# A change to a kernel

A Trainium2 kernel in Tile. Each change is traced through the code before it is run; then its result is given, and at the end why.

## The inputs

From the reference program:

~~~python
D_MODEL = 1024
BATCH = 1
SEQ = 1024
DEPTH = 1
DN_HEADS = 8
DN_HEAD_DIM = 128
DN_W = DN_HEADS * DN_HEAD_DIM
DN_CONV = 4
DN_CHUNK = 64
NSA_HEADS = 16
NSA_GROUPS = 4
NSA_REP = NSA_HEADS // NSA_GROUPS
NSA_HEAD_DIM = 64
NSA_W = NSA_HEADS * NSA_HEAD_DIM
NSA_KV_W = NSA_GROUPS * NSA_HEAD_DIM
CMP_LEN = 32
CMP_STRIDE = 16
CMP_HIDDEN = 2 * NSA_HEAD_DIM
SLC_LEN = 64
SLC_TOPK = 8
WINDOW = 256
ATT_QBLK = 128
SLC_QBLK = 64
D_FF = 4 * D_MODEL
IN_WIDTH = 4 * DN_W + 2 * DN_HEADS + NSA_W + 6 * NSA_KV_W + 3 * NSA_HEADS + 2 * D_MODEL
EPS = 1e-6
NEG = -1e30
FORCE = 1e9
kernel_name = "hybrid_gdn_nsa_parallel_block"
_drawn_inputs = setup_inputs
def setup_inputs(seed: int = 0) -> dict:
    key = jax.random.key(seed)
    ks = jax.random.split(key, 24)
    f32 = jnp.float32
    L = DEPTH
    def nrm(k, shape, scale):
        return jax.random.normal(k, shape, f32) * scale
    def gain(k, n):
        return 1.0 + 0.02 * jax.random.normal(k, (L, n), f32)
    dt = jnp.exp(jax.random.uniform(ks[4], (L, DN_HEADS), f32, math.log(1e-3), math.log(1e-1)))
    flat = CMP_LEN * NSA_HEAD_DIM
    return {
        "x": nrm(ks[0], (BATCH, SEQ, D_MODEL), 1.0),
        "norm_mix": gain(ks[1], D_MODEL),
        "w_in": nrm(ks[2], (L, D_MODEL, IN_WIDTH), D_MODEL ** -0.5),
        "dn_conv": nrm(ks[3], (L, DN_CONV, 3 * DN_W), DN_CONV ** -0.5),
        "dn_a_log": jnp.log(jax.random.uniform(ks[5], (L, DN_HEADS), f32, 1.0, 16.0)),
        "dn_dt_bias": dt + jnp.log(-jnp.expm1(-dt)),
        "dn_out_norm": gain(ks[6], DN_HEAD_DIM),
        "nsa_q_norm": gain(ks[7], NSA_HEAD_DIM),
        "nsa_k_norm_cmp": gain(ks[8], NSA_HEAD_DIM),
        "nsa_k_norm_slc": gain(ks[9], NSA_HEAD_DIM),
        "nsa_k_norm_win": gain(ks[10], NSA_HEAD_DIM),
        "cmp_pos_k": nrm(ks[11], (L, CMP_LEN, NSA_HEAD_DIM), 0.1),
        "cmp_w1_k": nrm(ks[12], (L, flat, CMP_HIDDEN), flat ** -0.5),
        "cmp_w2_k": nrm(ks[13], (L, CMP_HIDDEN, NSA_HEAD_DIM), CMP_HIDDEN ** -0.5),
        "cmp_pos_v": nrm(ks[14], (L, CMP_LEN, NSA_HEAD_DIM), 0.1),
        "cmp_w1_v": nrm(ks[15], (L, flat, CMP_HIDDEN), flat ** -0.5),
        "cmp_w2_v": nrm(ks[16], (L, CMP_HIDDEN, NSA_HEAD_DIM), CMP_HIDDEN ** -0.5),
        "w_proj_dn": nrm(ks[17], (L, DN_W, D_MODEL), DN_W ** -0.5),
        "w_proj_nsa": nrm(ks[18], (L, NSA_W, D_MODEL), NSA_W ** -0.5),
        "w_out": nrm(ks[19], (L, D_MODEL, D_MODEL), D_MODEL ** -0.5),
        "norm_mlp": gain(ks[20], D_MODEL),
        "w_up": nrm(ks[21], (L, D_MODEL, D_FF), D_MODEL ** -0.5),
        "w_down": nrm(ks[22], (L, D_FF, D_MODEL), D_FF ** -0.5),
    }
def setup_inputs(seed=0):
    import zlib
    import numpy as np
    out = dict(_drawn_inputs(seed))
    spreads = {}
    factors = {'norm_mix': 4.202,
     'dn_out_norm': 8.0,
     'nsa_q_norm': 8.0,
     'nsa_k_norm_cmp': 107.304,
     'nsa_k_norm_slc': 24.492,
     'nsa_k_norm_win': 25.612,
     'cmp_pos_k': 8.0,
     'cmp_pos_v': 26.704,
     'norm_mlp': 12.792}
    for name, (base, spread) in spreads.items():
        noise = np.random.default_rng([zlib.crc32(name.encode()), seed]).standard_normal(out[name].shape)
        drawn = base * np.exp(spread * noise) if base else spread * noise
        out[name] = __import__('jax').numpy.asarray(drawn.astype(out[name].dtype))
    for name, factor in factors.items():
        out[name] = (out[name] * factor).astype(out[name].dtype)
    return out
~~~

## The kernel

This version passes the check below. Parts that the changes do not touch are left out, as marked.

~~~python
from contextlib import ExitStack
from types import SimpleNamespace
import numpy as np
import concourse.bass as bass
import concourse.tile as tile
from concourse import mybir
from concourse._compat import with_exitstack
F32 = mybir.dt.float32
F32R = mybir.dt.float32r
BF16 = mybir.dt.bfloat16
AF = mybir.ActivationFunctionType
OP = mybir.AluOpType
AX = mybir.AxisListType
PSUM = bass.MemoryType.PSUM
DRAM = bass.MemoryType.DRAM
S = 1024
D = 1024
NT = 8
# ... lines 19 to 32 left out
def constants():
# ... lines 34 to 61 left out
    bt = pos // 64
    forced = (j == 0) | (j == bt)
    okm = ((j <= bt) & ~forced).astype(f).reshape(128, 128)
    addm = np.where(forced, 1e9, np.where(j <= bt, 0.0, -1e30)).astype(f).reshape(128, 128)
    def far(pos):
        v = np.stack([-f(slope(h)) * (pos - 512).astype(f) for h in range(16)]).reshape(4, 4, -1)
        out = []
        for _ in range(3):
            hi = (v.view(np.uint32) & np.uint32(0xFFFFF000)).view(f)
            out.append(hi)
# ... lines 72 to 87 left out
    for i, names in enumerate(CONST):
# ... lines 89 to 92 left out
        packs.append(np.ascontiguousarray(np.concatenate([parts[k] for k in names], axis=1)))
    return packs, at, kx, kcc
def prep(I):
    f = np.float32
    I = {k: np.asarray(v, dtype=f) for k, v in I.items()}
# ... lines 98 to 110 left out
    cst, _, kx, kcc = constants()
# ... lines 112 to 115 left out
    for n in ("k", "v"):
        cw1.append(I["cmp_w1_" + n][0].reshape(4, 4, 128, 128).transpose(0, 2, 1, 3))
        cpos.append(I["cmp_pos_" + n][0].reshape(16, 128).T)
    cw1, cpos = np.stack(cw1), np.stack(cpos)
    cw2 = np.stack([I[n][0] for n in ("cmp_w2_k", "cmp_w2_v")])
    wd = I["w_down"][0].reshape(32, 128, 2, 512).transpose(0, 2, 1, 3)
    return dict(
        x=con(I["x"][0].T.reshape(8, 128, 1024)), w_dn=units(dn, 32), w_gt=units(gt, 16), w_sm=units(sm, 1)[0], w_cp=units(w[:, 5136:5648], 4), w_nb=con(nb),
        w_pd=units(I["w_proj_dn"][0], 8), w_pn=units(pn, 8), w_o=units(I["w_out"][0], 8), w_u=units(I["w_up"][0], 32),
        w_d=con(wd), cols=con(cols), rows=con(rows), cw1=con(cw1), cpos=con(cpos), cw2=con(cw2),
        cst0=cst[0], cst1=cst[1], cst2=cst[2], kx=kx, kcc=kcc)
@with_exitstack
def body(ctx: ExitStack, tc: tile.TileContext, A, out):
    nc = tc.nc
    V, SC, GP, PE, SY = nc.vector, nc.scalar, nc.gpsimd, nc.tensor, nc.sync
    _, AT, _, _ = constants()
    PL, stacks = SimpleNamespace(), {}
    def pool(n, bufs=1, side="left", **kw):
        stacks[n] = ExitStack()
        setattr(PL, n, stacks[n].enter_context(tc.tile_pool(name=n, bufs=bufs, side=side, **kw)))
    def bank(n, bufs):
        pool(n, bufs, space=PSUM)
    def shut(*names):
        for n in names:
            stacks.pop(n).close()
    cp = ctx.enter_context(tc.tile_pool(name="consts", bufs=1))
    wp = ctx.enter_context(tc.tile_pool(name="wp", bufs=1))
    pool("cq")
    dr = ctx.enter_context(tc.tile_pool(name="scratch", bufs=1, space=DRAM))
    def f(ap):
        return ap.bitcast(F32) if ap.dtype == F32R else ap
    def act(o, i, fn=AF.Copy, **kw):
        return SC.activation(o, i, fn, **kw)
    def mm(o, l, r, start, stop):
        return PE.matmul(o, l, r, start=start, stop=stop, skip_group_check=True)
    def dup(ap, n):
        p = ap.shape[0]
        return ap.rearrange("p (n d) -> p n d", n=n).unsqueeze(2).to_broadcast([p, n, 2, 64])
    def split(src, hi, lo):
        act(hi, src)
        V.tensor_tensor(lo, src, f(hi), OP.subtract)
    def gemm(ps, ks):
        n = len(ks)
        for i, (lh, ll, rh, rl) in enumerate(ks):
            mm(ps, lh, rh, i == 0, False)
            mm(ps, lh, rl, False, False)
            mm(ps, ll, rh, False, i == n - 1)
    cst = {}
    def load_consts(pool, i):
        n = f"cst{i}"
        cst[i] = pool.tile([128, A[n].shape[1]], F32, name=n, bufs=1)
        SY.dma_start(cst[i], A[n])
    def K(n):
        i, o, w = AT[n]
        return cst[i][:, o:o + w]
    bank("ga", 1)
    bank("gb", 1)
    for n in "tsc":
        bank("p" + n, 2)
    pool("hp", side="right")
    pool("pb", side="right")
    pool("pa")
    xs = []
    sm_raw = PL.pa.tile([128, 8, 64], F32, name="smr")
    SY.dma_start(sm_raw, A["w_sm"])
    cols = cp.tile([128, A["cols"].shape[1]], F32, name="cols")
    SY.dma_start(cols, A["cols"])
    for half in range(2):
        for k in range(8):
            xs.append(PL.pa.tile([128, 512], F32, name=f"x{half}{k}"))
            SY.dma_start(xs[-1], A["x"][k, :, half * 512:(half + 1) * 512])
        if half == 0:
            load_consts(cp, 0)
            cp_raw = [wp.tile([128, 4, 128], F32, name="wr", bufs=3) for _ in range(2)]
            for i in range(2):
                SY.dma_start(cp_raw[i], A["w_cp"][0][:, 4 * i:4 * i + 4])
    ident = K("ident")
    rows = cp.tile([128, A["rows"].shape[1]], F32, name="rows")
    SY.dma_start(rows, A["rows"][0].partition_broadcast(128))
    mhalf = cp.tile([128, 64], F32, name="mhalf")
    GP.memset(mhalf, -0.5)
    def rsqrt(o, ss, scale, eps):
# ... lines 198 to 209 stand in the diff
        mm(p, K("ones"), flat(d), True, True)
        return p
    gcd = dr.tile([8, 1024], F32, name="gcd")
    ond = dr.tile([8, 128, 1024], F32, name="ond")
    odd = dr.tile([8, 128, 1024], F32, name="odd")
    mxd = dr.tile([8, 128, 1024], F32, name="mxd")
# ... lines 216 to 222 stand in the diff
    def parts(wr, w=128):
        wh = wp.tile([128, 4, w], F32R, name="wh", bufs=WB)
        wl = wp.tile([128, 4, w], F32R, name="wl", bufs=WB)
        act(wh, wr)
        V.tensor_tensor(wl, wr, f(wh), OP.subtract)
        return [(wh[:, k], wl[:, k]) for k in range(4)]
    def unit(src):
        ks = []
        for i in range(2):
            wr = wp.tile([128, 4, 128], F32, name="wr", bufs=3)
            SY.dma_start(wr, src[:, 4 * i:4 * i + 4])
            ks += parts(wr)
        return ks
    hh = PL.hp.tile([128, 8, S], F32R, name="hh")
    hl = PL.hp.tile([128, 8, S], F32R, name="hl")
    def proj(ps, ks, half):
        sl = slice(half * 512, (half + 1) * 512)
        gemm(ps, [(ks[k][0], ks[k][1], hh[:, k, sl], hl[:, k, sl]) for k in range(8)])
    HALF = [slice(0, 512), slice(512, 1024)]
    turn_g = [0]
    def gtile(w=512):
        turn_g[0] += 1
        if turn_g[0] % 2:
            return PL.gb.tile([128, w], F32, name="g") if hasattr(PL, "gb") else PL.pT.tile([128, w], F32, name="T")
        return PL.ga.tile([128, w], F32, name="g")
    def flat(ap):
        return ap.rearrange("p a b -> p (a b)")
    due = []
    def at(step, rank, fn, *args):
        due.append((step, rank, len(due), fn, args))
    sm = parts(sm_raw[:, 0:4], 64) + parts(sm_raw[:, 4:8], 64)
    rows_r = PL.hp.tile([128, 2, 512], F32, name="rr")
    col_r = PL.hp.tile([128, 8], F32, name="cr")
    def x_part(half, k):
        x = xs[8 * half + k]
        sl = HALF[half]
        act(hh[:, k, sl], x, AF.Copy, scale=cols[:, k:k + 1])
        V.scalar_tensor_tensor(hl[:, k, sl], x, cols[:, k:k + 1], f(hh[:, k, sl]), op0=OP.mult, op1=OP.subtract)
    def x_sums(half):
        sa = [PL.pa.tile([128, 512], F32, name=f"sa{i}") for i in range(2)]
        for k in range(8):
            if k % 4 == 0:
                act(sa[k // 4], xs[8 * half + k], AF.Square)
                continue
            sq = PL.pa.tile([128, 512], F32, name="sq", bufs=4)
            act(sq, xs[8 * half + k], AF.Square)
            (GP if half or k >= 4 else V).tensor_tensor(sa[k // 4], sa[k // 4], sq, OP.add)
        V.tensor_tensor(sa[0], *sa, OP.add)
        return sa[0]
    def x_root(half, sa):
        p = root_rows(sa, PL.ps, "s", PL.pa, col_r[:, 4 * half:4 * half + 4])
        act(rows_r[:, half], p)
    def small_out(half, ps):
        V.tensor_tensor(exT[:, HALF[half]], ps, rows_r[0:64, half], OP.mult)
    def by_block(ap):
        return ap.rearrange("p (b l) -> p b l", l=16)
    def cp_out(u, half, ps):
        x = CX["x", u]
        for q, o in ((slice(0, 64), 0), (slice(64, 128), S - 64)):
            dst = x[q, o:o + S].rearrange("p (l b) -> p b l", b=64)[:, 32 * half:32 * half + 32]
            V.tensor_tensor(dst, by_block(ps[q]), by_block(rows_r[q, half]), OP.mult)
        if half:
            SY.dma_start(x[64:128, 0:S - 64], x[0:64, 64:S])
            SY.dma_start(x[0:64, S:2 * S], x[64:128, S - 64:2 * S - 64])
    CX = {}
    exT = PL.pb.tile([64, S], F32, name="exT")
    CX["x", 0] = PL.pb.tile([128, 2 * S], F32, name="cx")
    p_sm, p_cp = gtile()[0:64], gtile()
    for k in range(8):
        x_part(0, k)
    proj(p_sm, sm, 0)
    CX["w", 0] = parts(cp_raw[0]) + parts(cp_raw[1])
    sa = x_sums(0)
    for k in range(8):
        x_part(1, k)
    proj(p_cp, CX["w", 0], 0)
    x_root(0, sa)
    small_out(0, p_sm)
    cp_out(0, 0, p_cp)
    sa = x_sums(1)
    p_sm, p_cp = [PL.pc.tile([128, 512], F32, name="c") for _ in range(2)]
    proj(p_sm[0:64], sm, 1)
    proj(p_cp, CX["w", 0], 1)
    x_root(1, sa)
    small_out(1, p_sm[0:64])
    cp_out(0, 1, p_cp)
    shut("pa")
# ... lines 310 to 317 left out
    def gating():
# ... lines 319 to 323 left out
        V.tensor_scalar(gates, gates, 0.5, 0.5, op0=OP.mult, op1=OP.add)
        gv = gates.rearrange("p t (h c) -> p t h c", c=3)
        V.tensor_tensor(gv[:, :, :, 0], gv[:, :, :, 0], K("anyv").unsqueeze(2).to_broadcast([128, 8, 16]), OP.mult)
        for qb in range(4):
            sl = pb.tile([128, 4, 32], F32, name="sl", bufs=2)
            V.tensor_copy(sl, ident[:, 32 * qb:32 * qb + 32].unsqueeze(1).to_broadcast([128, 4, 32]))
            pg = PL.ps.tile([128, NT, 4, 4, 3], F32, name="s")
            mm(pg.rearrange("p t g r c -> p (t g r c)"), sl.rearrange("p a b -> p (a b)"),
               gates.rearrange("p t c -> p (t c)"), True, True)
            for hf in range(2):
                for br in range(2):
                    o = slice(64 * hf, 64 * hf + 64)
                    V.tensor_copy(gq[o, br, :, :, qb::4].rearrange("p t g a -> p (t g) a"),
                                  pg[o, :, :, 2 * hf:2 * hf + 2, br + 1].rearrange("p t g a -> p (t g) a"))
        th = pb.tile([128, 8, NT], F32, name="th")
        act(th, ext[:, :, 0:8].rearrange("p t h -> p h t"), AF.Tanh, scale=0.5)
        V.tensor_scalar(beta, th, 0.5, 0.5, op0=OP.mult, op1=OP.add)
        V.tensor_scalar(hbeta, th, 0.25, 0.25, op0=OP.mult, op1=OP.add)
# ... lines 342 to 351 left out
        V.tensor_scalar(s1, e, 2.0, None, op0=OP.add)
# ... lines 353 to 360 left out
        V.scalar_tensor_tensor(ln, ln, 1.0, s1, op0=OP.add, op1=OP.mult)
        V.tensor_scalar(ln, ln, 2.0, None, op0=OP.mult)
        V.scalar_tensor_tensor(ln, xa, 0.0, ln, op0=OP.max, op1=OP.add)
        V.tensor_tensor(ln, ln, na.unsqueeze(2).to_broadcast([128, 8, NT]), OP.mult)
        pg = PL.pc.tile([128, 64], F32, name="c")
        mm(pg, K("tri"), ln.rearrange("p h t -> p (h t)"), True, True)
        act(gc, pg.rearrange("p (h t) -> p h t", t=NT))
        pg = PL.pc.tile([128, 64], F32, name="c")
        mm(pg, K("blk"), ln.rearrange("p h t -> p (h t)"), True, True)
        V.tensor_tensor(ek, pg.rearrange("p (h t) -> p h t", t=NT), gc, OP.subtract)
# ... lines 371 to 373 left out
        pg = PL.pc.tile([64, 128], F32, name="c")
        PE.transpose(pg, gc.rearrange("p h t -> p (h t)"), ident)
        gct = pb.tile([64, 128], F32, name="gct")
        act(gct, pg)
# ... lines 378 to 385 left out
        ps = gtile()
# ... lines 387 to 469 left out
        for half in range(2):
# ... lines 471 to 500 left out
    def t4(name, bufs, n=128):
        return pd.tile([128, 4, n], F32, name=name, bufs=bufs)
    def t2(name, bufs):
        return PL.p2.tile([128, 4, 128], F32, name=name, bufs=bufs)
# ... lines 505 to 513 left out
    def flip(src, pool="pt", name="tp"):
        pt = getattr(PL, pool).tile([128, 4, 128], F32, name=name)
        for i in range(4):
            PE.transpose(pt[:, i, :], src[:, i, :], ident)
# ... lines 518 to 544 left out
    def head(h, s0):
        H = {}
# ... lines 547 to 574 left out
        def k_natural(half):
            sl = S4[half]
            ps = flip(H.pop(("ac", 1, half)))
            sq = t4("tmp", 1)
# ... lines 579 to 620 left out
        def blocks():
# ... lines 622 to 646 left out
        def q_sums(half):
            sq = t4("tmp", 1)
# ... lines 649 to 657 left out
        def k_q(half):
            ac = H.pop(("ac", 0, half))
# ... lines 660 to 665 left out
        def v_natural(half):
            ps = flip(H.pop(("ac", 2, half)))
# ... lines 668 to 705 left out
        def chunk(c):
# ... lines 707 to 711 left out
            o, u, St = H["o", half], H["u", half], H.get("S")
            vn = vns[q]
            ps = PL.pc.tile([128, 128], F32, name="c")
            if St is None:
# ... lines 716 to 719 left out
            if c < 15:
# ... lines 721 to 723 left out
                if St is None:
# ... lines 725 to 728 left out
            mm(ps, H["qk", half].rearrange("p a b -> p (a b)")[:, k:k + 128], vn, St is None, True)
# ... lines 730 to 754 left out
        for half in range(2):
# ... lines 756 to 767 left out
        at(s0 + 5, 0, blocks)
# ... lines 769 to 774 left out
    def fill_rows(src, dst):
        w = {}
        def prep():
            w[0] = unit(src)
# ... lines 779 to 786 left out
    def fill_nb(u):
        w, X = [], {}
        def prep():
            for kp in range(4):
# ... lines 791 to 794 left out
                split(wr, wh, wl)
                w.append((wh, wl))
        def go(t):
# ... lines 798 to 806 left out
            sq = flat(t4("tmp", 1))[:, 0:256]
# ... lines 808 to 814 left out
        def turn(t):
            tk = slice(t * 128, (t + 1) * 128)
            x = X.pop(t)
# ... lines 818 to 836 left out
    for h in range(NDN):
# ... lines 838 to 840 left out
        fills = gts if h == 7 else nbs[6:] if h == 6 else [nbs[h], gts.pop(0)]
# ... lines 842 to 847 left out
    def tail_b():
        shut("pb")
        pool("pf", side="right")
        pool("p2", side="right")
        for i in range(2):
            vns.append(PL.p2.tile([128, 128], F32, name=f"vn{i}", bufs=1))
            GP.memset(vns[i], 0.0)
    def tail_c():
        shut("pc", "ps", "pt", "gb", "pd", "p2")
# ... lines 857 to 860 left out
    def tail_d():
        shut("pf", "hp")
# ... lines 863 to 905 left out
    def keys_half(g, c):
        ks, kd, _ = kk[g]
        sl = slice(c * 512, (c + 1) * 512)
        src = nsd[4 + g // 2:8:2, 64 * (g % 2):64 * (g % 2) + 64, sl].rearrange("b p t -> p b t")
        ra, rb = [PL.pn.tile([128, 2, 512], F32, name=n) for n in ("ra", "rb")]
        SY.dma_start(ra[0:64], src)
        SY.dma_start(ra[64:128], A["kx"][g, :, :, sl].rearrange("b p t -> p b t"))
        SY.dma_start(rb[0:64], src)
        SY.dma_start(rb[64:128], src)
# ... lines 915 to 921 left out
    def queries(g, t):
        raw = PL.pn.tile([128, 4, 128], F32, name="qraw", bufs=3)
        src = nsd[8 + 2 * g:10 + 2 * g, :, t * 128:(t + 1) * 128].rearrange("a (r d) t -> d (a r) t", r=2)
        SY.dma_start(raw[0:64], src)
        SY.dma_start(raw[64:128], src)
# ... lines 927 to 934 left out
    def item(i, g, t):
# ... lines 936 to 939 left out
        for br in range(2):
            t0 = 0 if br == 0 else max(0, t - 2)
            spans.append((t0, t + 1 - t0))
# ... lines 943 to 1048 left out
        def weights(br, k):
# ... lines 1050 to 1054 left out
            mm(g2(ps), ks[:, br, kt], g2(qc()), False, cap is None)
            if cap is not None:
# ... lines 1057 to 1063 left out
            elif ("sum", br) in X:
                adds.tensor_tensor(X["sum", br], X["sum", br], P, OP.add)
            elif ("one", br) in X:
                X["sum", br] = s = PL.pr.tile([128, 4, 128], F32, name=f"sum{br}", bufs=2 - br)
                adds.tensor_tensor(s, X.pop(("one", br)), P, OP.add)
            else:
                X["one", br] = P
        def values(br, k, first, last):
            vv = kk[g][2]
            P = X.pop((br, k))
# ... lines 1074 to 1134 left out
    def dn_rows(half):
        D_["o", half] = oh, ol = [PL.pr.tile([128, 8, 512], F32R, name=n) for n in ("oh", "ol")]
        for k in range(0, 8, 2):
            raw = PL.pn.tile([128, 2, 512], F32, name="ra" if k % 4 else "rb")
            SY.dma_start(raw, odd[k:k + 2, :, half * 512:half * 512 + 512].rearrange("a p t -> p a t"))
            split(raw, oh[:, k:k + 2], ol[:, k:k + 2])
# ... lines 1141 to 1145 left out
        if j == 0:
            D_["y"] = PL.ga.tile([128, 512], F32, name="g")
        for k in (2 * j, 2 * j + 1):
            mm(D_["y"], ks[k][0], oh[:, k], k == 0, False)
            mm(D_["y"], ks[k][0], ol[:, k], False, False)
            mm(D_["y"], ks[k][1], oh[:, k], False, k == 7)
    def dn_gate(half, c):
        sl = slice(half * 512, half * 512 + 512)
        th = PL.pr.tile([128, 512], F32, name="th", bufs=1)
        SY.dma_start(th, gtd[c, :, sl])
        V.scalar_tensor_tensor(th, th, 1.0, D_["y"], op0=OP.add, op1=OP.mult)
        SY.dma_start(mxd[c, :, sl], th)
    seq = [(g, t) for g in range(NG) for t in range(8)]
    for half in range(2):
        at3(0.2 + 16 * half, dn_rows, half)
        for c in range(8):
            e = 1.5 + 2 * (8 * half + c)
            if half and c >= 6:
                e = 22 + 2 * c
            at3(e - 0.5, dn_weights, half, c)
            for j in range(4):
                at3(e + j / 2, dn_part, half, c, j)
            at3(e + 1.8, dn_gate, half, c)
    at(END, -8, sparse_setup)
    for i, (g, t) in enumerate(seq):
        item(i, g, t)
    for e in sorted(due, key=lambda e: e[:3]):
        e[3](*e[4])
    shut("pn", "cq")
    pool("pw", 4)
    pool("py", 4)
    shut("po", "pm", "pT", "pS", "ga", "pr")
    pool("pf", 4, side="right")
    bank("pq", 4)
    def big(right):
        return (PL.pf if right else PL.pe).tile([128, 8, 512], F32R, name="big")
    def t512(p, name, bufs=None):
        return p.tile([128, 512], F32, name=name, **({} if bufs is None else dict(bufs=bufs)))
    rows_o, mixes, ks = [], [], {}
    for half in range(2):
        rows_o.append([PL.py.tile([128, 8, 512], F32R, name="o") for _ in range(2)])
        mixes.append([big(True) for _ in range(2)])
    def ns_rows(half):
        for k in range(8):
            raw = t512(PL.pw, "a11")
            SY.dma_start(raw, ond[k, :, HALF[half]])
            split(raw, rows_o[half][0][:, k], rows_o[half][1][:, k])
    def ns_merge(c, half):
        if c not in ks:
            ks[c] = unit(A["w_pn"][c])
        oh, ol = rows_o[half]
        mh, ml = mixes[half]
        th, md = t512(PL.pw, "a12"), t512(PL.pw, "a21")
        SY.dma_start(th, gtd[8 + c, :, HALF[half]])
        SY.dma_start(md, mxd[c, :, HALF[half]])
        py = t512(PL.pq, "V")
        gemm(py, [(*ks[c][k], oh[:, k], ol[:, k]) for k in range(8)])
        V.scalar_tensor_tensor(th, th, 1.0, py, op0=OP.add, op1=OP.mult)
        GP.tensor_tensor(md, md, th, OP.add)
        act(mh[:, c], md, AF.Copy, scale=0.5)
        V.scalar_tensor_tensor(ml[:, c], md, 0.5, f(mh[:, c]), op0=OP.mult, op1=OP.subtract)
    ns_rows(0)
    for c, half in [(0, 0), (1, 0), (0, 1), (1, 1)] + [(c, half) for c in range(2, 8) for half in range(2)]:
        if (c, half) == (1, 0):
            ns_rows(1)
        ns_merge(c, half)
    shut("py")
    pool("pe", 3)
    pool("p5")
    x1, sums = [[], []], [None, None]
    CB = 3
    def out_proj(half, c):
        mh, ml = mixes[half]
        if half == 0 or c >= CB:
            ks[c] = unit(A["w_o"][c])
        x = t512(PL.p5, "c", 8) if half else t512(PL.pw, "a12" if c < 4 else "a21")
        x1[half].append(x)
        SY.dma_start(x, A["x"][c, :, HALF[half]])
        ps = t512(PL.pq, "V")
        gemm(ps, [(*ks[c][k], mh[:, k], ml[:, k]) for k in range(8)])
# ... lines 1226 to 1239 stand in the diff
    def parts_of(n, src, i, eng=V):
        act(R[n][:, i], src)
        sub(R[n][:, 4 + i], src, f(R[n][:, i]), eng)
    def norm_first(r):
        R["raw"] = raw = f(big(False))
        R["B11"], R["B21"] = big(True), big(True)
        for k in range(8):
            V.scalar_tensor_tensor(raw[:, k], x1[0][k], cols[:, 8 + k:9 + k], r, op0=OP.mult, op1=OP.mult)
            parts_of("B21" if k >= 4 else "B11", raw[:, k], k % 4)
    def norm_second(r):
        raw = R["raw"]
        R["T2"], R["T3"] = big(True), big(True)
        b12, b22, t = [], [], []
        def head(j):
            b12.append(t512(PL.p5, "b", 4))
            V.scalar_tensor_tensor(b12[j], x1[1][j], cols[:, 8 + j:9 + j], r, op0=OP.mult, op1=OP.mult)
            sub(raw[:, j], b12[j], raw[:, j], V)
            b22.append(t512(PL.p5, "c", 8))
            V.scalar_tensor_tensor(b22[j], x1[1][4 + j], cols[:, 12 + j:13 + j], r, op0=OP.mult, op1=OP.mult)
        def second(j):
            t.append(t512(PL.p5, "c", 8))
            sub(t[j], b22[j], raw[:, j], V)
            parts_of("T2", t[j], j)
        head(0)
        for j in range(4):
            if j < 3:
                head(j + 1)
            second(j)
        yield
        for j in range(4):
            sub(b12[j], b22[j], b12[j])
            parts_of("T3", b12[j], j)
        R["T4"], R["T1"] = big(False), big(False)
        for j in range(4):
            sub(raw[:, 4 + j], raw[:, 4 + j], t[j])
            parts_of("T4", raw[:, 4 + j], j)
        yield
        for j in range(4):
            parts_of("T1", raw[:, j], j)
        R["B22"] = big(False)
# ... lines 1280 to 1289 stand in the diff
            src = {1: a11, 2: a12, 4: a22, 7: a11, 5: a21, 3: a12}[p]
        if p == 5:
            GP.tensor_tensor(a21, a21, a22, OP.add)
# ... lines 1293 to 1321 stand in the diff
        if p in (1, 2, 4, 5):
            ps = t512(PL.pq, "Q" if p == 1 else "V")
            if p in (1, 5):
                U[n, "q" if p == 1 else "w"] = ps
        else:
            ps = U[n, "w" if p == 3 else "q"]
        for k in range(4):
            ck = slice(k * 128, (k + 1) * 128)
            first, last = k == 0 and p in (1, 2, 4, 5), k == 3
# ... lines 1331 to 1410 stand in the diff
            mm(ps, wl[:, cj], ah, False, i == J - 1)
# ... lines 1412 to 1423 stand in the diff
        if (half, c) == (1, CB):
            norm_first(root(0))
    todo = list(order)
    ready = 0
    def run_up(q):
        nonlocal ready
        while ready < min(len(order), q + 1 + LEAD):
            up_prep(*order[ready])
            ready += 1
        up_mm(*order[q])
    END_U = order.index((NP - 1, 7))
    for q in range(len(order)):
        if q == 2:
            second = norm_second(root(1))
        if q in (2, 7, 8):
            next(second)
        run_up(q)
# ... lines 1441 to 1462 stand in the diff
    import concourse.bacc as _bacc
    from concourse.bass_utils import run_bass_kernel_spmd as _run
    arrays = prep(inputs)
    nc = _bacc.Bacc("TRN2", target_bir_lowering=False, num_devices=1)
    A, feed = {}, {}
    for n in _INS:
        feed[f"in_{n}_dram"] = arrays[n]
        A[n] = nc.dram_tensor(f"in_{n}_dram", arrays[n].shape, F32, kind="ExternalInput").ap()
    out = nc.dram_tensor("out_0_dram", (D, S), F32, kind="ExternalOutput").ap()
    with tile.TileContext(nc) as tc:
        body(tc, A, out)
    r = _run(nc, [feed], core_ids=[0])
    return np.ascontiguousarray(r.results[0]["out_0_dram"].reshape(D, S).T).reshape(1, S, D)
~~~

## The check

Each version is built for the chip and then run in the instruction-level simulator with its race detector on. The run must end, and the outputs must be finite and agree with the reference within bounds. A version can fail by a data race, a semaphore race, a deadlock, NaN or inf, wrong values, a read of memory that it has not written, or a refusal by the build. The simulator fills memory that was never written with NaN and refuses most reads of bytes that still belong to an earlier tile. Tile gives a tile its slot at its first write; tiles of one tag take their slots in the order in which the code first writes them, while other ready work may be reordered; a deadlock over slots is found when the kernel is built.

## Change 1, to the kernel above

~~~diff
--- before.py
+++ after.py
@@ -198,12 +198,13 @@
         n = ss.shape[1]
         V.tensor_scalar(o, ss, scale, eps, op0=OP.mult, op1=OP.add)
         GP.tensor_tensor(o, o, mhalf[:ss.shape[0], :n], OP.pow)
-    def root_rows(sa, ps, tag, sb, r4):
+    def root_rows(sa, ps, tag, sb, r4, rd=None):
         p = ps.tile([128, 512], F32, name=tag)
         for i in range(4):
             mm(p[:, i:i + 1], sa[:, i * 128:(i + 1) * 128], K("ones")[:, 0:1], True, True)
         rsqrt(r4, p[:, 0:4], 1.0 / D, EPS)
-        d = sb.tile([128, 4, 128], F32, name="rd", bufs=1)
+        d = sb.tile([128, 512], F32, name="rd" if rd is None else "tmp", bufs=rd or 1)
+        d = d.rearrange("p (a b) -> p a b", a=4)
         V.tensor_tensor(d, ident.unsqueeze(1).to_broadcast([128, 4, 128]),
                         r4.unsqueeze(2).to_broadcast([128, 4, 128]), OP.mult)
         p = ps.tile([128, 512], F32, name=tag)
@@ -216,7 +217,7 @@
     gtd = dr.tile([16, 128, 1024], F32, name="gtd")
     nsd = dr.tile([16, 128, 1024], F32, name="nsd")
     x1d = dr.tile([8, 128, 1024], F32, name="x1d")
-    acd = dr.tile([32, 128, 1024], F32, name="acd")
+    acd = dr.tile([16, 7, 128, 512], F32, name="acd")
     nvd = dr.tile([2, 1024, 256], F32, name="nvd")
     asc = [dr.tile([NT, ASTR], F32, name=f"asc{i}") for i in range(2)]
     xzs = [dr.tile([2, NT, ASTR], F32, name=f"xzs{i}") for i in range(2)]
@@ -1226,14 +1227,14 @@
         V.tensor_tensor(x, x, ps, OP.add)
         SY.dma_start(x1d[c, :, HALF[half]], x)
         if c == 0:
-            sums[half] = t512(PL.p5, "sa", 2)
+            sums[half] = t512(PL.p5, "u", 4)
             act(sums[half], x, AF.Square)
         else:
             sq = t512(PL.pw, "tmp", 2)
             act(sq, x, AF.Square)
             (V if half else GP).tensor_tensor(sums[half], sums[half], sq, OP.add)
     def root(half):
-        return root_rows(sums[half], PL.pq, "Q", PL.p5, PL.p5.tile([128, 4], F32, name="r4", bufs=1))
+        return root_rows(sums[half], PL.pq, "Q", PL.pw, PL.p5.tile([128, 4], F32, name="r4", bufs=1), 2)
     def sub(o, a, b, eng=None):
         (eng or GP).tensor_tensor(o, a, b, OP.subtract)
     R = {}
@@ -1280,10 +1281,10 @@
         for j in range(4):
             parts_of("B22", b22[j], j, GP)
         yield
-    def weights_of(blocks, p):
+    def weights_of(blocks, p, home):
         a11, a12, a21, a22 = [blocks.get(b) for b in ("a11", "a12", "a21", "a22")]
         if p == 6:
-            t = t512(PL.pw, "tmp", 2)
+            t = t512(home, "tmp", 2)
             sub(t, a22, a11, V)
             src = t
         else:
@@ -1293,29 +1294,49 @@
         wh = wp.tile([128, 512], F32R, name="wh", bufs=WB)
         wl = wp.tile([128, 512], F32R, name="wl", bufs=WB)
         split(src, wh, wl)
-        if p == 1:
-            sub(a11, a11, a21)
         if p == 6:
             sub(a12, a12, t)
         return wh, wl
     W = {}
-    def up_load(n):
-        W[n] = {}
-        for i in range(2):
-            for k in range(2):
-                a = t512(PL.pw, f"a{i + 1}{k + 1}")
+    def up_load(n, *blocks):
+        for b in blocks:
+            if n < NP:
+                i, k = int(b[1]) - 1, int(b[2]) - 1
+                a = t512(PL.pw, b, 2 if b == "a22" else None)
                 SY.dma_start(a.rearrange("p (a b) -> p a b", a=4), A["w_u"][2 * n + i][:, 4 * k:4 * k + 4])
-                W[n][f"a{i + 1}{k + 1}"] = a
+                W[n, b] = a
     SIDE = {1: "B11", 2: "B21", 6: "T2", 4: "T4", 7: "T3", 5: "T1", 3: "B22"}
-    U, F_ = {}, {}
+    U, F_, H, rest = {}, {}, {}, []
     def up_prep(n, p):
+        if p == 1 and n < 4:
+            up_load(n, "a11", "a21", "a12")
+            if n < 2:
+                up_load(n, "a22")
+        w = {b: W.get((n, b)) for b in ("a11", "a12", "a21", "a22")}
+        F_[n, p] = weights_of(w, p, PL.pw)
         if p == 1:
-            up_load(n)
-        F_[n, p] = weights_of(W[n], p)
-    def up_out(n, i, half, x):
+            sub(w["a11"], w["a11"], w["a21"])
+        if p == 5:
+            up_load(n + 2, "a22")
+            if n >= 2:
+                up_load(n + 2, "a11", "a21", "a12")
+    def up_out(n, p, x):
         act(x, x, AF.Relu)
         act(x, x, AF.Square)
-        SY.dma_start(acd[2 * n + i, :, HALF[half]], x)
+        H[n, p] = x
+        if p:
+            SY.dma_start(acd[n, p - 1], x)
+        else:
+            rest.append(n)
+    def up_sums(n):
+        b11, b21, b22, b12 = [H.pop((n, p)) for p in (1, 2, 3, 0)]
+        sub(b11, b12, b11, V)
+        t = t512(PL.p5, "c", 8)
+        sub(t, b22, b11, V)
+        sub(b12, b22, b12)
+        sub(b21, b21, t)
+        for p, x in [(7, b12), (5, b11), (6, t), (4, b21)]:
+            SY.dma_start(acd[n, p - 1], x)
     def up_mm(n, p):
         wh, wl = F_.pop((n, p))
         b = R[SIDE[p]]
@@ -1331,80 +1352,69 @@
             mm(ps, wh[:, ck], b[:, k], first, False)
             mm(ps, wh[:, ck], b[:, 4 + k], False, False)
             mm(ps, wl[:, ck], b[:, k], False, last)
+        n_sum = rest.pop() if rest else None
         if p in (1, 6, 7):
-            U[n, p] = x = t512(PL.p5, "b", 4) if p == 1 else t512(PL.p5, "c", 8)
+            U[n, p] = x = t512(PL.p5, *{1: ("u", 4), 6: ("b", 4), 7: ("c", 8)}[p])
             act(x, ps)
-        elif p == 2:
-            x = U.pop((n, 1))
-            V.tensor_tensor(x, x, ps, OP.add)
-            up_out(n, 0, 0, x)
         elif p == 4:
             x = t512(PL.p5, "c", 8)
             V.tensor_tensor(x, U[n, 7], ps, OP.add)
-            up_out(n, 1, 0, x)
+            up_out(n, 2, x)
         else:
-            x = U.pop((n, 7 if p == 5 else 6))
+            x = U.pop((n, {2: 1, 5: 7, 3: 6}[p]))
             V.tensor_tensor(x, x, ps, OP.add)
-            up_out(n, int(p == 5), 1, x)
+            up_out(n, {2: 1, 5: 3, 3: 0}[p], x)
+        if n_sum is not None:
+            up_sums(n_sum)
     NP, LEAD = 16, 4
     order = [(n, p) for n in range(4) for p in (1, 2)]
     for n in range(NP):
-        order += [(n, 6)] + [(n - 1, 3)] * (n > 0) + [(n, 7), (n, 4)]
-        order += [(n + 3, 1)] * (0 < n < NP - 3) + [(n, 5)] + [(n + 3, 2)] * (0 < n < NP - 3)
+        order += [(n, p) for p in (1, 2) if n >= 4]
+        order += [(n, 6)] + [(n - 1, 3)] * (n > 0) + [(n, p) for p in (7, 4, 5)]
     order.append((NP - 1, 3))
-    J = 4
-    NC = NP // J
-    dorder = []
-    for n in range(NC):
-        dorder += [(n, 1)] + [(n - 1, 3)] * (n > 0) + [(n, p) for p in (2, 6, 4, 7, 5)]
-    dorder.append((NC - 1, 3))
-    dorder = [(n, i, p) for n, p in dorder for i in range(J)]
+    J, NC = 8, 2
+    turns = [(1, 2, 6, 5, 7, 3, 4), (2, 1, 5, 6, 3, 7, 4)]
+    dorder = [(n, i, p) for n in range(NC) for p in turns[n] for i in range(J)]
+    ADDS = {1: [(0, 0)], 2: [(0, 0)], 6: [(0, 1)], 4: [(1, 0)], 7: [(1, 0), (1, 1)], 5: [(1, 1)], 3: [(0, 1)]}
+    LAST = {7: "a11", 3: "a12", 5: "a21", 4: "a22"}
+    RING = 6
     DW, DB, G_, DP, X1 = {}, {}, {}, {}, {}
-    LAST = {"a11": 7, "a12": 3, "a21": 5, "a22": 5, "b11": 5, "b12": 7, "b21": 4, "b22": 3}
     def down_load(n, i, b):
-        if n >= NC:
-            return
-        k = 2 * (J * n + i)
-        if b[0] == "a":
-            t = t512(PL.pw, b)
+        if n < NC:
+            k = 2 * (J * n + i)
             m, d = int(b[1]) - 1, int(b[2]) - 1
+            DW[n, i, b] = t = t512(PL.pg if d == 0 else PL.ph, b, J)
             SY.dma_start(t, A["w_d"][k + d, m])
-            DW[n, i, b] = t
-        else:
-            t = t512(PL.pg if b[2] == "1" else PL.ph, b, 4)
-            d, h = int(b[1]) - 1, int(b[2]) - 1
-            SY.dma_start(t, acd[k + d, :, HALF[h]])
-            DB[n, i, b] = t
-    def down_prep(n, i, p):
-        wgt = weights_of({b: DW.get((n, i, b)) for b in LAST}, p)
-        b11, b12, b21, b22 = [DB.get((n, i, b)) for b in ("b11", "b12", "b21", "b22")]
-        if p == 6:
-            t = t512(PL.pg, "bt", 2)
-            sub(t, b22, b11)
-            src = t
-        else:
-            src = {1: b11, 2: b21, 4: b21, 7: b12, 5: b11, 3: b22}[p]
-        if p == 7:
-            sub(b12, b22, b12)
-        ah = PL.pg.tile([128, 512], F32R, name="ah", bufs=6)
-        al = PL.pg.tile([128, 512], F32R, name="al", bufs=6)
-        split(src, ah, al)
-        if p == 1:
-            sub(b11, b12, b11)
-        if p == 6:
-            sub(b21, b21, t)
+    def down_side(q):
+        if q < len(dorder):
+            n, i, p = dorder[q]
+            DB[q] = t = t512(PL.pg, "bb", RING)
+            SY.dma_start(t, acd[J * n + i, p - 1])
+    def down_prep(q):
+        n, i, p = dorder[q]
+        w = {b: DW.get((n, i, b)) for b in ("a11", "a12", "a21", "a22")}
+        wgt = weights_of(w, p, PL.ph)
+        ah = PL.pg.tile([128, 512], F32R, name="ah", bufs=5)
+        al = PL.pg.tile([128, 512], F32R, name="al", bufs=5)
+        split(DB.pop(q), ah, al)
+        if n and p == 1:
+            sub(w["a11"], w["a11"], w["a21"])
+        e = q - J - 5
+        if 0 <= e < J:
+            sub(DW[0, e, "a11"], DW[0, e, "a11"], DW[0, e, "a21"])
         G_[n, i, p] = wgt, (ah, al)
-        for b, q in LAST.items():
-            if q == p:
-                down_load(n + 1, i, b)
+        if p in LAST:
+            down_load(n + 1, i, LAST[p])
+        down_side(q + RING)
     def down_mm(n, i, p):
         (wh, wl), (ah, al) = G_.pop((n, i, p))
+        at_ = turns[n].index(p)
         fresh = p in (1, 2, 4, 5)
         key = {1: "q", 6: "q", 7: "q", 5: "w", 3: "w"}.get(p, "v")
         if fresh and i == 0:
-            DP[n, key] = [t512(PL.pq, "Q" if p == 1 else "V") for _ in range(4)]
+            DP[key] = [t512(PL.pq, "QV"[(at_ + n) % 2]) for _ in range(4)]
         for j in range(4):
-            ps = DP[n, key][j]
+            ps = DP[key][j]
             cj = slice(j * 128, (j + 1) * 128)
             mm(ps, wh[:, cj], ah, fresh and i == 0, False)
             mm(ps, wh[:, cj], al, False, False)
@@ -1412,12 +1422,11 @@
         if i < J - 1:
             return
         for j in range(4):
-            for m, h in {1: [(0, 0)], 2: [(0, 0)], 6: [(0, 1)], 4: [(1, 0)], 7: [(1, 0), (1, 1)], 5: [(1, 1)],
-                         3: [(0, 1)]}[p]:
+            for m, h in ADDS[p]:
                 c = 4 * m + j
                 x = X1[c, h]
-                V.tensor_tensor(x, x, DP[n, key][j], OP.add)
-                if n == NC - 1 and p == {(0, 0): 2, (0, 1): 3, (1, 0): 7, (1, 1): 5}[m, h]:
+                V.tensor_tensor(x, x, DP[key][j], OP.add)
+                if n == NC - 1 and not any((m, h) in ADDS[o] for o in turns[n][at_ + 1:]):
                     SY.dma_start(out[c * 128:(c + 1) * 128, HALF[h]], x)
     for half, c in [(half, c) for c in range(CB) for half in range(2)] + [(half, c) for half in range(2) for c in range(CB, 8)]:
         out_proj(half, c)
@@ -1441,22 +1450,33 @@
         if q == END_U:
             shut("pf")
             pool("pg", side="right")
-    shut("p5", "pe")
+            for i in range(J):
+                down_load(0, i, "a11")
+                if i < RING:
+                    down_side(i)
+    up_sums(rest.pop())
+    shut("p5", "pe", "pw")
     pool("ph")
-    for b in ("a11", "b11", "a21", "b12", "a12", "b21", "a22", "b22"):
+    for i in range(J):
+        down_load(0, i, "a12")
+        if i % 2:
+            c = i // 2
+            X1[c, 0] = t512(PL.ph, f"x{c}0", 1)
+            SY.dma_start(X1[c, 0], x1d[c, :, HALF[0]])
+    for b in ("a21", "a22"):
         for i in range(J):
             down_load(0, i, b)
-    for h in range(2):
-        for c in range(8):
+    for h, m in [(1, 0), (1, 1), (0, 1)]:
+        for c in range(4 * m, 4 * m + 4):
             X1[c, h] = t512(PL.ph, f"x{c}{h}", 1)
             SY.dma_start(X1[c, h], x1d[c, :, HALF[h]])
     ready = 0
     for q in range(len(dorder)):
         while ready < min(len(dorder), q + 1 + LEAD):
-            down_prep(*dorder[ready])
+            down_prep(ready)
             ready += 1
         down_mm(*dorder[q])
-    shut("pg", "ph", "pw", "pq")
+    shut("pg", "ph", "pq")
 _INS = ["x", "w_dn", "w_gt", "w_sm", "w_cp", "w_nb", "w_pd", "w_pn", "w_o", "w_u", "w_d", "cols", "rows", "cw1", "cpos",
         "cw2", "cst0", "cst1", "cst2", "kx", "kcc"]
 def kernel(**inputs):
~~~

### Trace

1. The hunks, in diff order.
 - `root_rows` gains `rd`. Its tile `d` becomes `[128, 512]`, viewed as `[128, 4, 128]`, under tag `rd` (bufs 1) or `tmp` (bufs `rd`).
 - `acd` becomes `[16, 7, 128, 512]`: one plane per block pair and product.
 - `sums` moves to p5 tag `u` (4); `root` puts its diagonal in pw `tmp` (2).
 - `weights_of` takes `home`, and the `p == 1` subtraction leaves it.
 - `up_load`/`up_prep` load block by block; `a22` has 2 slots.
 - `up_out`, `up_sums` and `up_mm` store seven operands per n; P1 goes to `u`, P6 to `b`, P7 to `c`.
 - `order`, `dorder`, `ADDS` and `LAST` are rewritten; J=8, NC=2.
 - `down_load`, `down_side`, `down_prep` and `down_mm` use pg `a11`, `a21`, `bb`, `ah`, `al`, ph `a12`, `a22`, `tmp`, and PSUM tags chosen by parity.
 - At the end, early loads come at `END_U`, pw is shut earlier, and the x1 loads are reordered.

2. `root_rows`: does the new tile keep its meaning? `d.rearrange("p (a b) -> p a b", a=4)` gives 4x128, and `flat(d)` merges it back to 512. The pa call has `rd=None`, so tag `rd` stays at 2 KiB. In pw, every `tmp` request has bufs 2 and shape [128, 512]. Closed.

3. Tag `u`. First writes run sums0, sums1, u0, u1, u2, ... over 4 slots. u2 needs sums0, which is read by `root(0)` inside `out_proj` before the up loop. u3 needs sums1, read by `root(1)` at q=2, before (1,1) writes u1. u4, written at (4,1), needs u0, released by `up_sums(0)`. `rest` receives 0 at (0,3), and the next `up_mm`, (1,7), pops it, far ahead of (4,1). No slot cycle.

4. Tags `b` and `c`. U[0,6] takes a `b` at q=8; the four `b12` tiles are last read when the generator resumes at q=7. Each later `b` lives from (n,6) to `up_sums(n)` at (n+1,7), so two or three are live. For `c`, at (n+1,7) the live ones are b22 and b21 of n, U[n+1,7] and `t`: four of 8. Closed.

5. Up weights. n=0 and 1 load all four blocks at p=1; n=2 and 3 load three. At (0,5) `up_load(2, "a22")` reuses n=0's slot; its readers p=6, 4 and 5 precede it in code, and (2,6) comes later. At (2,5) n=4 is loaded: a11 of n=0 ended at p=7, a12 at (0,3), a21 at p=5. At (14,5), n=16 fails `if n < NP`. The subtraction `sub(w["a11"], w["a11"], w["a21"])` follows the p=1 split and precedes p=5's change of a21 and p=6's read. Closed.

6. PSUM in the up phase. For n>=4, (n,1) takes the Q bank of n-4, last used at (n-4,7). V holds w of n-1 from (n-1,5) to (n-1,3), while (n,2) takes one of the other V banks. Four suffice.

7. Do the seven operands match the old ones? Formerly blocks were b11 (p2), b21 (p4), b22 (p5), b12 (p3). Now H keys 1, 2, 3 and 0 hold those same blocks. `up_sums` gives b12-b11, then t=b22-(b12-b11), b22-b12 and b21-t, stored at indices 4, 5, 6 and 3, that is p=5, 6, 7, 4. The raw ones sit at 0, 1 and 2 for p=1, 2, 3. All equal the old `down_prep` sources. The in-place changes come after stores that read the same tiles; Tile tracks those write-after-read pairs. n=15 is handled by the trailing `up_sums(rest.pop())`, before any side with p of 4 to 7 is read.

8. `END_U`: pf closes after (15,7). Remaining products use T4, T1 and B22, all `big(False)` in pe. pg then needs 8·2048·2 + 6·2048 + 10·2048 = 65536 bytes; pf had 4·16384 = 65536. p5 gains 2 KiB (u 8 for sa 4 and rd 2), pw loses 4 KiB. ph holds 16+16+4+32 = 68 KiB where p5, pe and pw (over 110 KiB) were shut. Fits. The early sides read `acd[0..5, 0]`, stored long before; pools close in stack order p5, pe, pw.

9. Down weights, n=0, order 1,2,6,5,7,3,4. p=1 is q 0..7; p=6 for i is q=16+i. The deferred subtraction for e runs at q=13+e, so i=0: 13 before 16; i=7: 20 before 23. p=5 starts changing a21 at q=24, after it. For n=1, order 2,1,5,6,3,7,4: p=2 reads a12 before p=6 changes it, `n and p == 1` subtracts before p=5, and p=3 and p=7 follow p=6 and p=1. Could `LAST` free a block too soon? a21 ends at 5, a11 at 7, a12 at 3, a22 at 4 under the n=0 order: correct. Each n=1 load follows the last reader in the same prep.

10. Rings. `down_prep(q)` splits side q, then loads q+6 into the slot just read; q=106..111 stop at `len(dorder)`=112. With LEAD 4, preps q..q+4 are live: five `ah`/`al`, bufs 5; prep q+4 reuses q-1, whose matmuls precede it. `WB` is in a left-out line; the up and down leads are unchanged, so demand on `wh` stays five.

11. PSUM in the down phase. n=0: p1 Q, p2 V, p5 V (after p2 is added), p4 Q (after p7). n=1: p2 V (after p3 of n=0), p1 Q (after p4), p5 V, p4 V (after p3). Each set of four reuses banks whose group is already drained. Start flags fall only on `fresh and i == 0`, on whole-bank tiles.

12. Sums. q adds P1, then P1+P6, then with P7; w adds P5, then P5+P3: both orders keep 1<6<7 and 5<3. Final stores: (0,0) at p1, (0,1) at p3, (1,1) at p7, (1,0) at p4, each the last entry in turns[1]. X1's three later loops plus the odd-i loop cover all 16 tiles before use.

13. No fault is found. The riskiest new access is the deferred in-place change of a11 for n=0 against p=6; `e = q - J - 5` closes it three preps ahead. What remains uncertain is the left-out `WB`. The forecast is a pass.

Verdict before the run: it passes the check (chance of passing: 86 in 100).

### Result

The version passed the check. It also gave the right result on a Trainium2 chip.

## Why change 1 passed

A near version produced NaN or inf:

~~~text
NonfiniteError: acd_143 has 65536 nan elements, 100%
~~~

From that version to this one:

~~~diff
--- before.py
+++ after.py
@@ -1374,5 +1374,5 @@
     order.append((NP - 1, 3))
     J, NC = 8, 2
-    turns = [(1, 2, 6, 5, 7, 3, 4), (1, 5, 6, 3, 7, 2, 4)]
+    turns = [(1, 2, 6, 5, 7, 3, 4), (2, 1, 5, 6, 3, 7, 4)]
     dorder = [(n, i, p) for n in range(NC) for p in turns[n] for i in range(J)]
     ADDS = {1: [(0, 0)], 2: [(0, 0)], 6: [(0, 1)], 4: [(1, 0)], 7: [(1, 0), (1, 1)], 5: [(1, 1)], 3: [(0, 1)]}
@@ -1455,4 +1455,5 @@
                 if i < RING:
                     down_side(i)
+    up_sums(rest.pop())
     shut("p5", "pe", "pw")
     pool("ph")
~~~

The easiest place to break is the last pair. `up_out` stores only planes 0, 1 and 2 of `acd[n]`; after product 3 it stores nothing and only queues the pair by `rest.append(n)`. `up_sums(n)` writes the other four (p=5, 7, 6, 4). Inside the loop, `n_sum = rest.pop() if rest else None` is read by the next `up_mm`, so pair n is finished by a later product. After (15,3), the last entry of `order`, there is no later `up_mm`. The line `up_sums(rest.pop())` after the loop writes `acd[15, 3..6]` before `down_side` can load them.

The near version lacks that line. Its message, 65536 NaN elements and 100%, is exactly one plane of 128·512 in `acd`. Its second turn puts p=5 after p=1, so the plane is likely `acd[15, 4]`, the first unwritten one loaded (n=1, i=7). The check's text says never-written memory is NaN, and that rule plus the code decides.

The `turns` hunk differs too. With p=6 before p=2 in n=1, `sub(a12, a12, t)` would change `a12` before p=2 uses it, giving wrong values. That is not run separately. The passing order, 2 before 6, avoids it.

The trace in hindsight. Step 7 decided it: it saw that "n=15 is handled by the trailing `up_sums(rest.pop())`", which is the line the near version lacks. Step 9 also closed the order risk, with "p=2 reads a12 before p=6 changes it".

Step 4 is false where it says "two or three are live" for tag `b`: U[n,6] lives from (n,6) to `up_sums(n)` at (n+1,7), and (n+2,6) comes later, so at most two are live. The slot conclusion stands. Step 3 puts `root(0)` inside `out_proj`; the code calls it in the loop around `out_proj`, at `(half, c) == (1, CB)`, which is still before the up loop.

Step 10 rested on the left-out `WB`; the pass settles that it suffices. Step 13 named the deferred `a11` subtraction as riskiest, while the near version broke at the flush of the last pair.

To carry over. When a change defers part of each iteration's work to the next iteration, check that the last iteration's part is run after the loop and before its first reader, and that a reordered sequence keeps each raw read ahead of the in-place change of that block.
